# A change to a kernel

A Trainium2 kernel in Tile. Each change is traced through the code before it is run; then its result is given, and at the end why.

## The reference

~~~python
import jax, jax.numpy as jnp
from jax import lax
import numpy as np
D_MODEL = 1024
BATCH = 1
SEQ = 1024
DEPTH = 1
N_HEADS = 8
HEAD_DIM = 64
ATTN_WIDTH = N_HEADS * HEAD_DIM
IDX_HEADS = 8
IDX_DIM = 64
TOPK_MAX = 256
Q_BLOCK = 64
POOL_WIDTH = D_MODEL - ATTN_WIDTH
POOL_WINDOWS = (2, 4, 8, 16)
N_POOL_GROUPS = len(POOL_WINDOWS)
POOL_GROUP_DIM = POOL_WIDTH // N_POOL_GROUPS
D_FF = -(-8 * D_MODEL // (3 * 256)) * 256
ROPE_THETA = 10000.0
LN_EPS = 1e-5
ALPHA = (2.0 * DEPTH) ** 0.25
BETA = (8.0 * DEPTH) ** -0.25
N_MOD = 6
IN_SPLITS = (ATTN_WIDTH, ATTN_WIDTH, ATTN_WIDTH, POOL_WIDTH,
             IDX_HEADS * IDX_DIM, IDX_DIM, IDX_HEADS)
W_IN_COLS = sum(IN_SPLITS)
kernel_name = "hymba_dsa_pool_deepnorm_adaln"
def layer_norm(x, g, b):
    xf = x.astype(jnp.float32)
    mu = jnp.mean(xf, axis=-1, keepdims=True)
    var = jnp.mean(jnp.square(xf - mu), axis=-1, keepdims=True)
    y = (xf - mu) * lax.rsqrt(var + LN_EPS)
    return (y * g.astype(jnp.float32) + b.astype(jnp.float32)).astype(x.dtype)
def rope(x, pos):
    d = x.shape[-1]
    inv_freq = ROPE_THETA ** (-jnp.arange(0, d, 2, dtype=jnp.float32) / d)
    ang = pos[:, None] * inv_freq[None, :]
    cos = jnp.cos(ang)[None, :, None, :]
    sin = jnp.sin(ang)[None, :, None, :]
    xf = x.astype(jnp.float32)
    x1, x2 = jnp.split(xf, 2, axis=-1)
    out = jnp.concatenate([x1 * cos - x2 * sin, x2 * cos + x1 * sin], axis=-1)
    return out.astype(x.dtype)
def dsa_sparse_attention(q, k, v, iq, ik, iw):
    B, S = q.shape[0], q.shape[1]
    k_sel = min(TOPK_MAX, S // 4)
    nblk = S // Q_BLOCK
    pos_k = jnp.arange(S)
    ik_f = ik.astype(jnp.float32)
    def to_blocks(a):
        return a.reshape((B, nblk, Q_BLOCK) + a.shape[2:]).swapaxes(0, 1)
    def one_block(args):
        qb, iqb, iwb, t0 = args
        pos_q = t0 + jnp.arange(Q_BLOCK)
        causal = pos_k[None, :] <= pos_q[:, None]
        logits = jnp.einsum('bqhd,bsd->bqhs', iqb.astype(jnp.float32), ik_f) * (IDX_DIM ** -0.5)
        w = iwb.astype(jnp.float32) * (IDX_HEADS ** -0.5)
        score = jnp.einsum('bqh,bqhs->bqs', w, jax.nn.relu(logits))
        score = jnp.where(causal[None], score, -jnp.inf)
        _, idx = lax.top_k(score, k_sel)
        kg = jax.vmap(lambda kb, ib: kb[ib])(k, idx)
        vg = jax.vmap(lambda vb, ib: vb[ib])(v, idx)
        valid = idx <= pos_q[None, :, None]
        s = jnp.einsum('bqhd,bqkhd->bhqk', qb.astype(jnp.float32),
                       kg.astype(jnp.float32)) * (HEAD_DIM ** -0.5)
        s = jnp.where(valid[:, None], s, -jnp.inf)
        p = jax.nn.softmax(s, axis=-1)
        o = jnp.einsum('bhqk,bqkhd->bqhd', p, vg.astype(jnp.float32))
        return o.astype(q.dtype)
    starts = jnp.arange(nblk, dtype=jnp.int32) * Q_BLOCK
    out = lax.map(one_block, (to_blocks(q), to_blocks(iq), to_blocks(iw), starts))
    return out.swapaxes(0, 1).reshape(B, S, N_HEADS * HEAD_DIM)
def causal_multiscale_pool(u):
    B, S = u.shape[0], u.shape[1]
    ug = u.reshape(B, S, N_POOL_GROUPS, POOL_GROUP_DIM).astype(jnp.float32)
    cs = jnp.concatenate([jnp.zeros((B, 1, N_POOL_GROUPS, POOL_GROUP_DIM), jnp.float32),
                          jnp.cumsum(ug, axis=1)], axis=1)
    t = jnp.arange(S)
    outs = []
    for g, win in enumerate(POOL_WINDOWS):
        start = jnp.maximum(t + 1 - win, 0)
        sums = cs[:, t + 1, g] - cs[:, start, g]
        cnt = (t + 1 - start).astype(jnp.float32)
        outs.append(sums / cnt[None, :, None])
    pooled = jnp.stack(outs, axis=2)
    return (pooled - ug).astype(u.dtype)
def hybrid_mixer(h, w_in, w_pool, pool_scale, w_o):
    B, S = h.shape[0], h.shape[1]
    proj = h @ w_in
    offs = list(np.cumsum(IN_SPLITS)[:-1])
    q, k, v, u, iq, ik, iw = jnp.split(proj, offs, axis=-1)
    pos = jnp.arange(S, dtype=jnp.float32)
    q = rope(q.reshape(B, S, N_HEADS, HEAD_DIM), pos)
    k = rope(k.reshape(B, S, N_HEADS, HEAD_DIM), pos)
    v = v.reshape(B, S, N_HEADS, HEAD_DIM)
    iq = rope(iq.reshape(B, S, IDX_HEADS, IDX_DIM), pos)
    ik = rope(ik[:, :, None, :], pos)[:, :, 0, :]
    attn = dsa_sparse_attention(q, k, v, iq, ik, iw)
    pooled = causal_multiscale_pool(u)
    pool_out = jnp.einsum('bsgc,gcd->bsgd', pooled, w_pool).reshape(B, S, POOL_WIDTH) * pool_scale
    return jnp.concatenate([attn, pool_out], axis=-1) @ w_o
def swiglu(h, w_gate, w_up, w_down):
    return (jax.nn.silu(h @ w_gate) * (h @ w_up)) @ w_down
def setup_inputs(seed: int = 0) -> dict:
    key = jax.random.key(seed)
    ks = jax.random.split(key, 16)
    f32 = jnp.float32
    x = jax.random.normal(ks[0], (BATCH, SEQ, D_MODEL), f32)
    c = jax.random.normal(ks[1], (BATCH, D_MODEL), f32)
    w_mod = jax.random.normal(ks[2], (DEPTH, D_MODEL, N_MOD * D_MODEL), f32) * (0.5 * D_MODEL ** -0.5)
    b_mod = 0.02 * jax.random.normal(ks[3], (DEPTH, N_MOD * D_MODEL), f32)
    col_scale = np.concatenate([
        np.full(ATTN_WIDTH, 1.0), np.full(ATTN_WIDTH, 1.0),
        np.full(ATTN_WIDTH, BETA), np.full(POOL_WIDTH, BETA),
        np.full(IDX_HEADS * IDX_DIM, 1.0), np.full(IDX_DIM, 1.0), np.full(IDX_HEADS, 1.0)
    ]).astype(np.float32) * (D_MODEL ** -0.5)
    w_in = jax.random.normal(ks[4], (DEPTH, D_MODEL, W_IN_COLS), f32) * jnp.asarray(col_scale)
    w_pool = jax.random.normal(ks[5], (DEPTH, N_POOL_GROUPS, POOL_GROUP_DIM, POOL_GROUP_DIM), f32) * (POOL_GROUP_DIM ** -0.5)
    pool_scale = 1.0 + 0.1 * jax.random.normal(ks[6], (DEPTH, POOL_WIDTH), f32)
    w_o = jax.random.normal(ks[7], (DEPTH, D_MODEL, D_MODEL), f32) * (BETA * D_MODEL ** -0.5)
    ln1_g = 1.0 + 0.02 * jax.random.normal(ks[8], (DEPTH, D_MODEL), f32)
    ln1_b = 0.02 * jax.random.normal(ks[9], (DEPTH, D_MODEL), f32)
    w_gate = jax.random.normal(ks[10], (DEPTH, D_MODEL, D_FF), f32) * (D_MODEL ** -0.5)
    w_up = jax.random.normal(ks[11], (DEPTH, D_MODEL, D_FF), f32) * (BETA * D_MODEL ** -0.5)
    w_down = jax.random.normal(ks[12], (DEPTH, D_FF, D_MODEL), f32) * (BETA * D_FF ** -0.5)
    ln2_g = 1.0 + 0.02 * jax.random.normal(ks[13], (DEPTH, D_MODEL), f32)
    ln2_b = 0.02 * jax.random.normal(ks[14], (DEPTH, D_MODEL), f32)
    return {"x": x, "c": c, "w_mod": w_mod, "b_mod": b_mod, "w_in": w_in,
            "w_pool": w_pool, "pool_scale": pool_scale, "w_o": w_o,
            "ln1_g": ln1_g, "ln1_b": ln1_b, "w_gate": w_gate, "w_up": w_up,
            "w_down": w_down, "ln2_g": ln2_g, "ln2_b": ln2_b}
def reference(x, c, w_mod, b_mod, w_in, w_pool, pool_scale, w_o,
              ln1_g, ln1_b, w_gate, w_up, w_down, ln2_g, ln2_b):
    for l in range(DEPTH):
        mod = jax.nn.silu(c) @ w_mod[l] + b_mod[l]
        shift1, scale1, gate1, shift2, scale2, gate2 = [m[:, None, :] for m in jnp.split(mod, N_MOD, axis=-1)]
        h = x * (1.0 + scale1) + shift1
        mix = hybrid_mixer(h, w_in[l], w_pool[l], pool_scale[l], w_o[l])
        x = layer_norm(ALPHA * x + gate1 * mix, ln1_g[l], ln1_b[l])
        h = x * (1.0 + scale2) + shift2
        ffn = swiglu(h, w_gate[l], w_up[l], w_down[l])
        x = layer_norm(ALPHA * x + gate2 * ffn, ln2_g[l], ln2_b[l])
    return x
_drawn_inputs = setup_inputs
def setup_inputs(seed=0):
    import zlib
    import numpy as np
    out = dict(_drawn_inputs(seed))
    spreads = {}
    factors = {'b_mod': 8.0,
     'pool_scale': 8.0,
     'ln1_g': 8.841,
     'ln1_b': 8.357,
     'ln2_g': 7.54,
     'ln2_b': 7.87}
    for name, (base, spread) in spreads.items():
        noise = np.random.default_rng([zlib.crc32(name.encode()), seed]).standard_normal(out[name].shape)
        drawn = base * np.exp(spread * noise) if base else spread * noise
        out[name] = __import__('jax').numpy.asarray(drawn.astype(out[name].dtype))
    for name, factor in factors.items():
        out[name] = (out[name] * factor).astype(out[name].dtype)
    return out
~~~

## The kernel

This version passes the check below. Parts that the changes do not touch are left out, as marked.

~~~python
import math
from contextlib import ExitStack
import numpy as np
import concourse.bass as bass
import concourse.tile as tile
from concourse import mybir
from concourse.masks import make_identity
from concourse._compat import with_exitstack
F32 = mybir.dt.float32
F32R = mybir.dt.float32r
I32 = mybir.dt.int32
I16 = mybir.dt.int16
# ... lines 13 to 16 left out
P = 128
S = 1024
D = 1024
NT = S // P
KT = D // P
NH = 8
HD = 64
TOPK = 256
FF = 2816
NFP = FF // P // 2
ALPHA = 2.0 ** 0.25
LN_EPS = 1e-5
WINDOWS = (2, 4, 8, 16)
BIG = 1.0e30
NEG = -3.0e38
NOT_TAKEN = -(2.0 ** 100)
TILES_A = [[4, 3], [2]]
TILES_V = [7, 6, 5]
PIN = "VAG"
W_POOL = (1, 3)
AHEAD = 2
AHEAD_SMALL = 2
NORM = 2
NORM_SMALL = 2
STEP_ORDER = "SPNT"
COPY_N = 4
COPY_V = (0,)
START_A = 5
MODS = (8, 2)
Q_AT = ((1, 0), (2, 0))
WARM = 66
SLACK = {"V": 0.3, "A": 0.4}
# ... lines 49 to 57 stand in the diff
def f_(ap):
    return ap.bitcast(F32)
class Times:
    GRAIN = 64
    def __init__(self):
        self.sbuf = [np.zeros(4096), np.full(4096, " "), np.zeros(4096), np.full(4096, " ")]
        self.psum, self.prev = {}, {}
        self.dma = 0.0
        self.fill = None
    def place(self, ap):
        if ap.name in self.prev or ap.name in self.psum:
            p = self.psum.setdefault(ap.name, [np.zeros(2), np.full(2, " "), np.zeros(2), np.full(2, " ")])
            o = ap.offset % 1024
            return p, slice(o // 512, (o + ap.shape[-1] - 1) // 512 + 1) if len(ap.shape) == 2 else slice(0, 2)
        rng = getattr(ap.tensor, "manual_sbuf_range", None)
        if rng is None:
            return None
        es = {F32: 4, F32R: 4, I32: 4}.get(ap.dtype, 2)
        dims = list(ap.ap)
        lo = ap.offset % dims[0][0] if dims[0][0] else ap.offset
        hi = lo
        for st, n in dims[1:]:
            if st < 0:
                lo += st * (n - 1)
            else:
                hi += st * (n - 1)
        g = self.GRAIN
        return self.sbuf, slice((rng[0] + es * lo) // g, (rng[0] + es * hi) // g + 1)
    def ready(self, q, outs, ins):
        t = 0.0
        for aps, kinds in ((outs, (0, 2)), (ins, (0,))):
            for ap in aps:
                if (p := self.place(ap)) is not None:
# ... lines 91 to 96 left out
    def done(self, q, outs, ins, t):
        for aps, k in ((ins, 2), (outs, 0)):
            for ap in aps:
                if (p := self.place(ap)) is not None:
                    p[0][k][p[1]] = np.maximum(p[0][k][p[1]], t) if k else t
                    p[0][k + 1][p[1]] = q
class Queue:
    def __init__(self, tc, eng, name, pinned, times):
        self.tc, self.eng, self.name, self.pinned, self.times, self.t = tc, eng, name, pinned, times, 0.0
    def cost(self, op, out, k):
        n = 1
        for s_ in out.shape[1:]:
            n *= s_
        if self.name == "T":
# ... lines 111 to 113 left out
        if self.name == "G":
# ... lines 115 to 118 left out
    def __getattr__(self, op):
        f = getattr(self.eng, op)
        def call(*a, **k):
            tm = self.times
            aps = [x for x in list(a) + list(k.values()) if hasattr(x, "tensor")]
# ... lines 124 to 130 left out
            if tm.fill is not None:
# ... lines 132 to 148 left out
):
    nc = tc.nc
    pinned, times = set(), Times()
    V, A, G, T, SP = (Queue(tc, e, n, pinned, times) for e, n in
                      ((nc.vector, "V"), (nc.scalar, "A"), (nc.gpsimd, "G"), (nc.tensor, "T"), (nc.sync, "S")))
    area, at = {}, (nc.sbuf_base + 31) // 32 * 32
    for nm_, words in (("H", 16384), ("K", 8192), ("V", 8192), ("W", 8192), ("X", 8640), ("C", 1280),
                       ("R", 3072), ("G", 1024), ("T", 2048)):
        area[nm_] = at
# ... lines 158 to 161 left out
    def buf(where, off, n, name, dt=F32):
        return nc.alloc_sbuf_tensor_at(f"{name}_{where}{off}", [P, n], dt, offset=area[where] + 4 * off).ap()
    n_ps = [0]
    ps_ring = {"ps1": [], "ps2": []}
    def ps_tile(pool, tag, n, depth, nm):
# ... lines 167 to 170 left out
        ring.append(t[:, 0:n].name)
        return t
    def psA(nm="pa"):
        return ps_tile(ps1, "ps1", 512, 4, nm)
    def psB(nm="pb"):
        return ps_tile(ps2, "ps2", 1024, 2, nm)
    hT = [buf("H", k * 2048, 2048, "hT", F32R) for k in range(KT)]
    WS = [buf("W", k * 2048, 2048, "ws", F32R) for k in range(4)]
    RAW = [buf("R", i * 1024, 1024, "raw") for i in range(3)]
    GR = buf("G", 0, 1024, "gr")
# ... lines 181 to 183 left out
    def const(n):
        a = C[:, co[0] : co[0] + n]
        co[0] += n
        assert co[0] <= 768
# ... lines 188 to 195 left out
    G.memset(ones, 1.0)
    cmask = const(256)
    G.memset(cmask, 0.0)
    G.affine_select(cmask[:, 128:256], cmask[:, 128:256], pattern=[[-1, P]], compare_op=ALU.is_ge,
# ... lines 200 to 211 left out
    def split(dst, raw, n, lo_eng=None):
        A.activation(dst[:, 0:n], raw, AF.Copy)
        (lo_eng or V).tensor_tensor(dst[:, n : 2 * n], raw, f_(dst[:, 0:n]), ALU.subtract)
    def load_w(dst, src, lo_eng=None):
        raw = raw_slot()
        SP.dma_start(raw, src)
        split(dst, raw, 1024, lo_eng)
# ... lines 219 to 224 left out
    SPLITS = ((0, 0), (0, 1), (1, 0))
    def mm_k(ps, lhs, rhs, ks):
        for k in ks:
            for m, (a, b) in enumerate(SPLITS):
                T.matmul(ps, lhs(k, a), rhs(k, b), start=(k == 0 and m == 0), stop=(k == KT - 1 and m == 2))
# ... lines 230 to 239 left out
    warm = psA("warm")
    for _ in range(WARM):
        T.transpose(warm[:, 0:P], ident, ident)
    psq = {}
    pb0, pb1 = psB("iq"), psB("iq")
    psq[2], psq[3] = pb0[:, 0:512], pb0[:, 512:1024]
    psq[4], psq[5] = pb1[:, 0:512], pb1[:, 512:1024]
    psq[6] = psA("iq")
    psk = [psA("ik"), psA("ik")]
# ... lines 249 to 253 left out
    for j in range(KT):
# ... lines 255 to 273 left out
        V.tensor_tensor(hT[j][:, 1024:2048], xt, f_(hT[j][:, 0:1024]), ALU.subtract)
        if j % 2 == 0:
            split(WS[j // 2], raw_iq, 1024, G if j else V)
# ... lines 277 to 282 left out
    cs = GR
# ... lines 284 to 290 left out
    def rope(eng, dst, tmp, src, cosv, sinv):
        sv = src.rearrange("p n (two d) -> p n two d", two=2)
# ... lines 293 to 295 left out
        eng.tensor_tensor(dst, src, cosv, ALU.mult)
        eng.tensor_tensor(dst, dst, tmp, ALU.add)
# ... lines 298 to 310 left out
    def rope_pool(t, pp):
# ... lines 312 to 314 left out
        rope_tok(G, raw, ptmp, t)
        return raw
    def proj_pieces(t, w0=0):
        pp = psA("pj")
        def piece(k0):
            return lambda: mm_k(pp, lambda k, a: hh(k, a, t * P, P), lambda k, b: ww(k, b, 0, 512), [k0, k0 + 1])
        return pp, [piece(k0) for k0 in range(0, KT, 2)]
    q_spill = []
    raws = {}
    def q_evac(t, pp):
        q_spill.append((t, rope_pool(t, pp)))
    def q_flush(keep):
        while len(q_spill) > keep:
            t, raw = q_spill.pop(0)
# ... lines 329 to 336 left out
    MRING = [buf("T", 0, 1024, "modraw"), buf("T", 1024, 1024, "modraw"), buf("X", 6528, 1024, "modraw"),
# ... lines 338 to 342 left out
    def gate_acc(row, acc, ring, ahead):
        slots = []
        def load(k):
            if k < KT:
                wm = ring()
                SP.dma_start(wm, wmg_in[row, k])
                slots.append(wm)
# ... lines 350 to 365 left out
    def mods():
# ... lines 367 to 387 left out
        for k in range(3):
            wms.append(ring[(16 + k) % 3])
            SP.dma_start(wms[k], wmg_in[1, k])
        for k in range(KT):
# ... lines 392 to 395 left out
            if k + 3 < KT:
                wms.append(ring[(16 + k + 3) % 3])
# ... lines 398 to 401 left out
        for c in range(2):
            pm = psA("gt")
            cc = slice(c * 512, (c + 1) * 512)
            T.matmul(pm, ones, acc[:, cc], start=True, stop=True)
# ... lines 406 to 415 left out
    pk = [psA("ikt"), psA("ikt")]
    for t in range(NT):
        T.transpose(pk[t // 4][:, (t % 4) * 128 : (t % 4) * 128 + 72], ikst[0:72, t * P : (t + 1) * P], ident[0:72, 0:72])
# ... lines 419 to 423 left out
    for c in range(2):
# ... lines 425 to 427 left out
        V.tensor_scalar(wq8.rearrange("p (t h) -> p t h", h=8)[:, c * 4 : c * 4 + 4, :], pv[:, :, 64:72],
                        float(np.float32(8.0 ** -0.5)), None, ALU.mult)
    rope_tok(V, iq_raw(2), iqtmp, 2)
    for kp in range(3):
        split(WS[kp], raws[kp], 1024, V if kp == 1 else G)
# ... lines 433 to 438 left out
    for i in range(3, NT):
        rope_tok(G, iq_raw(i), ptmp, i)
    qpend = []
    pp, pcs = proj_pieces(0)
# ... lines 443 to 448 left out
    def q_transpose(src):
        pt = psA("qT")
        for pr in range(4):
            T.transpose(pt[:, pr * P : (pr + 1) * P], src[:, pr * P : (pr + 1) * P], ident)
        return pt
    def q_operands(pt, qa, ql):
# ... lines 455 to 461 left out
        V.tensor_tensor(lv[0:64], pv[0:64], f_(qv[0:64, :, 0, :]), ALU.subtract)
        V.tensor_tensor(lv[64:128], pv[64:128], f_(qv[64:128, :, 1, :]), ALU.subtract)
    def chunks(n):
        return [(c, min(512, n - c)) for c in range(0, n, 512)]
    def scores_pair(ps_e, ps_o, qa, ql, pr, kE, kO, n):
        for ps_, e, ks in ((ps_e, 0, kE), (ps_o, 1, kO)):
            for c0, w in chunks(n):
                T.matmul(ps_[:, c0 : c0 + w], qa[:, (2 * pr + e) * P : (2 * pr + e + 1) * P], ks[:, c0 : c0 + w],
                         start=True, stop=False)
        for c0, w in chunks(n):
            for ps_, e, ks in ((ps_e, 0, kE), (ps_o, 1, kO)):
                rows = slice(64 * e, 64 * e + 64)
                T.matmul(ps_[:, c0 : c0 + w], ql[rows, pr * P : (pr + 1) * P], ks[rows, c0 : c0 + w],
                         start=False, stop=True)
    pt2 = q_transpose(iq_raw(2))
    for c in range(2):
        pt = psA("ikT")
        for t in range(4):
            T.transpose(pt[0:64, t * P : (t + 1) * P], ikr[:, (c * 4 + t) * 64 : (c * 4 + t + 1) * 64], ident)
# ... lines 481 to 483 left out
        V.tensor_tensor(ikE[64:128, cc], pt[0:64, :], f_(ikE[0:64, cc]), ALU.subtract)
        V.tensor_tensor(ikO[0:64, cc], pt[0:64, :], f_(ikE[0:64, cc]), ALU.subtract)
# ... lines 486 to 490 left out
    qpend.append((0, pp))
# ... lines 492 to 495 left out
    assert o == 4224
# ... lines 497 to 504 left out
    kD = buf("T", 0, 960, "keysD")
    k4 = buf("T", 960, 320, "keys4")
    k5 = buf("T", 1280, 384, "keys5")
    junkA = buf("T", 1664, 384, "junkA").bitcast(BF16)
# ... lines 509 to 513 left out
    def bisect(tiles, cols, on_act):
# ... lines 515 to 523 left out
        w_ = lambda i: (i + 1) / 8
        for m, i in enumerate(tiles):
            yield "V", 1.13 * w_(i)
            V.tensor_scalar(trash(i), score(i), 0.0, 0.0, ALU.is_ge, ALU.add, accum_out=one(cntc, m))
        yield "V", 0.6
        V.tensor_scalar(pr, cntc, float(TOPK), None, ALU.is_ge)
        V.tensor_scalar(sg, pr, 2.0, -1.0, ALU.mult, ALU.add)
        V.tensor_scalar(flip, pr, 32768.0, -32768.0, ALU.mult, ALU.add)
        for m, i in enumerate(tiles):
            n = P * (i + 1)
            V.tensor_scalar(one(kp, m), one(pr, m), -float(2 * TOPK - 1 - n), -float(n - TOPK + 1), ALU.mult, ALU.add)
        for m, i in enumerate(tiles):
            yield "V", 1.1 * w_(i)
            hv = score(i).bitcast(I16).rearrange("p (n two) -> p n two", two=2)
            V.tensor_tensor(kv[i], hv[:, :, 1], one(flip, m).to_broadcast([P, P * (i + 1)]), ALU.bitwise_xor)
            if on_act:
                V.tensor_scalar(one(thr, m), one(kp, m), -2.0, -float(P * (i + 1)), ALU.mult, ALU.add)
        sum_w = sum(w_(i) for i in tiles)
        def search_v(bits, base, low):
            V.memset(cand, float(1 << (bits - 1)))
            for b in range(bits - 1, -1, -1):
                yield "V", 0.35 + 0.72 * sum_w
                for m, i in enumerate(tiles):
# ... lines 547 to 549 left out
                V.tensor_scalar(pr, cntc, 0.0, float(1 << b), ALU.is_ge, ALU.mult)
                off = -float(1 << (b - 1)) if b > 0 else -1.0
                V.scalar_tensor_tensor(cand, pr, off, cand, ALU.add, ALU.add)
        def search_a(bits, low):
            V.memset(cand, 0.5 - float(1 << (bits - 1)))
            for b in range(bits - 1, -1, -1):
# ... lines 556 to 561 left out
                if UPDATE == "V":
                    V.tensor_tensor(pr, cntc, thr, ALU.is_ge)
                    V.tensor_scalar(pr, pr, -float(1 << b), half, ALU.mult, ALU.add)
                    V.tensor_tensor(cand, cand, pr, ALU.add)
                else:
                    G.tensor_tensor(pr, cntc, thr, ALU.subtract)
                    G.tensor_scalar(pr, pr, 0.0, -float(1 << b), ALU.is_ge, ALU.mult)
                    G.tensor_scalar(pr, pr, half, 0.0, ALU.add, ALU.add)
                    G.tensor_tensor(cand, cand, pr, ALU.add)
# ... lines 571 to 574 left out
        for m, i in enumerate(tiles):
            yield "V", 1.8 * w_(i)
# ... lines 577 to 580 left out
            if on_act:
                V.tensor_scalar(one(thr, m), one(ng, m), -2.0, -float(P * (i + 1)), ALU.mult, ALU.add)
# ... lines 583 to 588 left out
        for m, i in enumerate(tiles):
            n = P * (i + 1)
            sc = score(i)
            T1 = one(M, m)
            eq, lt = kv[i].bitcast(BF16), trash(i)
            yield "V", 1.7 * w_(i) + 0.1
            V.tensor_scalar(eq, sc, T1, None, ALU.is_equal)
            V.tensor_scalar(lt, sc, T1, float(TOPK - n), ALU.is_lt, ALU.add, accum_out=one(ng, m))
            V.tensor_scalar(one(ng, m), one(ng, m), -0.5, None, ALU.add)
            yield "V", 1.6 * w_(i)
# ... lines 599 to 601 left out
            yield "V", 1.8 * w_(i)
# ... lines 603 to 606 left out
    queues = {"V": V, "A": A, "G": G}
    streams = []
    def open_stream(*a):
        pinned.update(PIN)
        b = bisect(*a)
        streams.append([T.t, next(b), b])
# ... lines 613 to 624 left out
    def need(i):
        while i not in biased:
            advance(min(streams, key=start))
    def fill(q, until):
        while True:
            todo = [st for st in streams if (st[1][0] == q.name and start(st) + st[1][1] <= until + SLACK.get(q.name, 0.0))
                    or (st[1][0] == "G" and start(st) < until)]
            if not todo:
                return
            advance(min(todo, key=start))
    n_rr = [0]
    qt = [1, None, []]
    def q_piece():
# ... lines 638 to 641 left out
        qt[2].pop(0)()
        if not qt[2]:
            qpend.append((qt[0], qt[1]))
            qt[0] += 1
    for i in range(2, NT):
        if i == START_A:
            for q, tiles in enumerate(TILES_A):
# ... lines 649 to 652 left out
        for pr in range(4):
            pe, po = psB("lg"), psB("lg")
# ... lines 655 to 671 left out
            if pr == 2 and qpend:
                q_flush(1)
                q_evac(*qpend.pop(0))
        dg = sc[:, n - P : n]
        G.affine_select(dg, dg, pattern=[[-1, P]], compare_op=ALU.is_ge, fill=NEG, base=0, channel_multiplier=1)
# ... lines 677 to 687 left out
    def u_mm(g, c):
        pp = psA("u")
# ... lines 690 to 692 left out
    def u_take(g, c, pp):
# ... lines 694 to 698 left out
        for s in range(g + 1):
            nxt = ub[via[s]]
            sh = 1 << s
            (G if s else V).tensor_tensor(nxt[:, 16:PADW], cur[:, 16:PADW], cur[:, 16 - sh : PADW - sh], ALU.add)
            cur = nxt
        G.tensor_tensor(cur[:, 16:32], cur[:, 16:32], cnt[:, g * 16 : (g + 1) * 16], ALU.mult)
        u_cur[g] = cur, own
    def u_split(g):
        cur, own = u_cur[g]
        V.scalar_tensor_tensor(cur[:, 16:PADW], cur[:, 16:PADW], 1.0 / WINDOWS[g], own[:, 16:PADW], ALU.mult, ALU.subtract)
        A.activation(phi, cur[:, 16:PADW], AF.Copy)
    def u_split2(g):
        cur, own = u_cur[g]
        V.tensor_tensor(plo, cur[:, 16:PADW], f_(phi), ALU.subtract)
    pouts = [buf("K", q * 1024, 1024, "pout") for q in range(2)]
    def u_pool(g):
        pout = pouts[g % 2]
        po = [psA("po"), psA("po")]
        for c in range(2):
            c0 = slice(c * 512, (c + 1) * 512)
            for n_, (wl, xs) in enumerate(((0, phi), (512, phi), (0, plo))):
                T.matmul(po[c], wps[:, wl + g * P : wl + (g + 1) * P], xs[:, c0], start=n_ == 0, stop=n_ == 2)
# ... lines 721 to 723 left out
    def k_transpose(t, raw):
        pt = psA("kT")
        for pr in range(4):
            T.transpose(pt[:, pr * P : (pr + 1) * P], raw[:, pr * P : (pr + 1) * P], ident)
# ... lines 728 to 731 left out
        V.tensor_tensor(kv[64:128, :, 0, :], pv[0:64], f_(kv[0:64, :, 0, :]), ALU.subtract)
        V.tensor_tensor(kv[0:64, :, 1, :], pv[64:128], f_(kv[64:128, :, 1, :]), ALU.subtract)
    def v_take(t, pp):
        A.activation(vst[t // 4][:, t % 4], v3(pp), AF.Copy)
    def gate_fin(dst, acc, row, base):
        SP.dma_start(base, bg_in[row : row + 1, :].to_broadcast([P, 1024]))
        for c in range(2):
            pm = psA("gt")
            cc = slice(c * 512, (c + 1) * 512)
            T.matmul(pm, ones, acc[:, cc], start=True, stop=True)
            V.tensor_tensor(dst[:, cc], base[:, cc], pm, ALU.add)
# ... lines 743 to 747 left out
    def w_split(kp):
        split(WS[kp], raws[kp], 1024, G if kp in W_POOL else V)
# ... lines 750 to 753 left out
    def at_(slot, f):
        late.setdefault(slot, []).append(f)
    while qt[2] or qt[0] < NT:
        q_piece()
    w_loads(wu_in)
    for i in range(4):
        G.memset(ub[i][:, 0:16], 0.0)
    for kp in range(4):
        w_split(kp)
    while qpend:
        q_flush(1)
        q_evac(*qpend.pop(0))
# ... lines 766 to 779 left out
    for n_, (kind, a, b) in enumerate(groups):
        if n_ in PAIRS:
            pb = psB("pair")
            held[n_], held[n_ + 1] = pb[:, 0:512], pb[:, 512:1024]
            pair = [(held[q_], u_f(*groups[q_][1:]) if kind == "u" else t_f(groups[q_][1])) for q_ in (n_, n_ + 1)]
# ... lines 785 to 788 left out
        else:
            held[n_] = psA("pj")
            (u_f(a, b) if kind == "u" else t_f(a))(held[n_], range(KT))
        pp = held[n_]
# ... lines 793 to 798 left out
        if kind == "u":
# ... lines 800 to 804 left out
        elif kind == "k":
# ... lines 806 to 809 left out
        if n_ == 20:
            at_(n_, lambda: gate_fin(GR, macc, 0, raw_slot()))
        for f in late.pop(n_, []):
# ... lines 813 to 821 left out
    ptb = [[buf("H", (2 * s_ + e) * 2048, 2048, "pT").rearrange("p (j q) -> p j q", j=8) for e in (0, 1)] for s_ in (0, 1)]
    smr = buf("H", 8192, 6144, "sm")
    qabh = buf("H", 14336, 1536, "qab", F32R)
    qabw = [buf("W", 2048 * i, 1536, "qab", F32R) for i in (0, 1)]
# ... lines 826 to 832 left out
    def q_make(i, raw, pt=None):
        b = qab[i]
        qops[i] = (b[:, 0:1024], b[:, 1024:1536])
        q_operands(pt if pt is not None else q_transpose(raw), *qops[i])
    for s_ in (last, last + 1):
        if s_ == last:
            qr = {i: q_load(i) for i in (7, 6)}
            qp = {i: q_transpose(qr[i]) for i in (7, 6)}
        for f in late.pop(s_, []):
            f()
    assert not late, late
# ... lines 844 to 850 left out
    def u_scores(u):
# ... lines 852 to 854 left out
        if n <= 512:
            both = psB("s")
            pse, pso = both[:, 0:512], both[:, 512:1024]
        else:
            pse, pso = psB("s"), psB("s")
        scores_pair(pse, pso, qa, ql, pr, kst[:, 2 * pr, :], kst[:, 2 * pr + 1, :], n)
        live[u] = [pse, pso]
    def u_exp(u):
# ... lines 863 to 869 left out
        for e, pp in enumerate(live[u]):
# ... lines 871 to 876 left out
            o_.append((sm, su))
        live[u] = o_, cols[:, 2:4]
    def u_norm(u):
        o_, sums = live[u]
        V.reciprocal(sums, sums)
        for sm, su in o_:
            G.tensor_scalar(sm, sm, su, 0.0, ALU.mult, ALU.add)
    n_cp = [0]
    def u_trans(u):
        g, pr, i = u
        for e, (sm, st) in enumerate(live.pop(u)[0]):
            for j0 in range(0, i + 1, 4):
                m = min(4, i + 1 - j0)
                pt = psA("pT")
                for j in range(m):
                    T.transpose(pt[:, j * P : (j + 1) * P], sm[:, (j0 + j) * P : (j0 + j + 1) * P], ident)
                pv = pt[:, 0 : m * P].rearrange("p (j q) -> p j q", q=P)
                q0 = (i % 2) * P
                dst = ptb[pr % 2][e][:, j0 : j0 + m, q0 : q0 + P]
                n_cp[0] += 1
                if n_cp[0] % COPY_N in COPY_V:
                    V.tensor_copy(dst, pv)
                else:
                    A.activation(dst, pv, AF.Copy)
    def pair_pv(g, pr):
        po = psA("o")
        J = 2 * g + 1
        for m, j in enumerate([0] + [J] + list(range(1, J))):
            q0 = P if j == J else 0
            for e in (0, 1):
                T.matmul(po[64 * e : 64 * e + 64, q0:256], vst[j // 4][:, j % 4, 2 * pr + e], ptb[pr % 2][e][:, j, q0:256],
                         start=(m == 0), stop=(m == J))
        return po
    def pair_cat(g, pr, po):
        ca = cat_slot(g)
        A.activation(ca[:, pr * 256 : (pr + 1) * 256], po[:, 0:256], AF.Copy)
        V.tensor_tensor(ca[:, 1024 + pr * 256 : 1024 + (pr + 1) * 256], po[:, 0:256], f_(ca[:, pr * 256 : (pr + 1) * 256]), ALU.subtract)
    HR = buf("H", 0, 28672, "hr", F32R)
    WO = [buf("V", 4096 + q * 2048, 2048, "wo", F32R) for q in (0, 1)] + [HR[:, 16384 + q * 2048 : 16384 + (q + 1) * 2048] for q in range(6)]
    wo_raw = {}
    def wo_load(k):
        wo_raw[k] = raw_slot()
        SP.dma_start(wo_raw[k], wo_in[k])
        G.tensor_tensor(wo_raw[k], wo_raw[k], GR, ALU.mult)
# ... lines 921 to 923 left out
    PLT0 = buf("T", 0, 2048, "plT", F32R).rearrange("p (a q t) -> p a q t", a=2, q=4)
# ... lines 925 to 928 left out
    def pool_split(q):
        r = pl_raw[q].rearrange("p (g t) -> p g t", t=256)
        for hi, lo, src in ((PLT0[:, 0, q], PLT0[:, 1, q], r[:, 0]),
                            (PLT[:, ::-1, 0, q], PLT[:, ::-1, 1, q], r[:, 1:4])):
            A.activation(hi, src, AF.Copy)
            V.tensor_tensor(lo, src, f_(hi), ALU.subtract)
# ... lines 935 to 940 left out
    for n_, u in enumerate(units):
        g, pr, i = u
        for step in STEP_ORDER:
            if step == "S":
                while nxt < nu and nxt <= n_ + (AHEAD if units[nxt][0] > 1 else AHEAD_SMALL):
# ... lines 946 to 948 left out
            elif step == "P" and i % 2 == 1 and n_ > 0:
                pair_cat(*units[n_ - 1][0:2], pair_pv(*units[n_ - 1][0:2]))
            elif step == "N":
                while nrm < nu and nrm <= n_ + (NORM if units[nrm][0] > 1 else NORM_SMALL):
                    u_norm(units[nrm])
                    nrm += 1
            elif step == "T":
# ... lines 956 to 970 left out
    while streams:
# ... lines 972 to 985 left out
    XR = [buf("X", t * 1024, 1024, "res") for t in range(NT)]
    ORDER = [7, 6, 5, 4, 3, 2, 1, 0]
    for t in ORDER:
        SP.dma_start(XR[t], x_in[t * P : (t + 1) * P, :])
# ... lines 990 to 996 left out
    def layer_norm_tile(z, parts=(0, 512, 1024), affine=None):
        c = stat_cols(32)
        v, y, a, nm, w, mv, st = c[:, 0:1], c[:, 1:2], c[:, 2:3], c[:, 3:4], c[:, 4:5], c[:, 6:8], c[:, 8 : 2 + 6 * len(parts)]
        for q, (lo, hi) in enumerate(zip(parts, parts[1:])):
# ... lines 1001 to 1009 left out
        if affine is None:
# ... lines 1011 to 1013 left out
        g, b, cols = affine
        for lo, hi in cols:
            V.scalar_tensor_tensor(z[:, lo:hi], z[:, lo:hi], mv[:, 0:1], g[:, lo:hi], ALU.subtract, ALU.mult)
        if len(cols) == 1:
            G.tensor_scalar(z, z, y, 0.0, ALU.mult, ALU.add)
            G.tensor_tensor(z, z, b, ALU.add)
# ... lines 1020 to 1022 left out
    def wo_mm(pp, t, k, c):
        for m, (a, b) in enumerate(SPLITS):
            T.matmul(pp, cat_op(k, a, t), WO[k][:, b * 1024 + c * 512 : b * 1024 + (c + 1) * 512],
                     start=(k == 0 and m == 0), stop=(k == KT - 1 and m == 2))
    def wo_evac(t, c, pp):
        z = XR[t][:, c * 512 : (c + 1) * 512]
        V.scalar_tensor_tensor(z, z, float(np.float32(ALPHA)), pp, ALU.mult, ALU.add)
    B11, T3, T2, B21, T1, T4, B22 = range(7)
    TOK = HR.rearrange("p (i b w) -> p i b w", b=7, w=1024)
    STAGE = [buf("W", g * 2048, 2048, "stage") for g in range(4)]
    def staged(i, b):
        s_, q = (0 if b in (B11, B21, B22, 7) else 1), {B11: 0, B21: 1, B22: 2, 7: 3, T1: 0, T2: 1, T3: 2, T4: 3}[b]
        return STAGE[(1 if i == 3 else 3) - s_][:, q * 512 : (q + 1) * 512]
    def region_t(t):
        z, i = XR[t], (7 - t) // 2
        for c in range(2):
            q = staged(i, (B11, B21, 7, B22)[2 * (t % 2) + c])
            pt = psA("xT")
            for k in range(4):
                T.transpose(pt[:, k * P : (k + 1) * P], z[:, (4 * c + k) * P : (4 * c + k + 1) * P], ident)
            for k in range(4):
                kk = 4 * c + k
                s_, b_ = h2c[:, kk : kk + 1], h2c[:, 8 + kk : 9 + kk]
                dst = q[:, k * P : (k + 1) * P]
                if c == 0 and t < 2:
                    V.tensor_scalar(dst, pt[:, k * P : (k + 1) * P], s_, b_, ALU.mult, ALU.add)
                else:
                    A.activation(dst, pt[:, k * P : (k + 1) * P], AF.Identity, bias=b_, scale=s_)
    def region_sums(i):
        f = lambda b: staged(i, b)
        q12 = f(7)
        V.tensor_tensor(f(T1), q12, f(B11), ALU.subtract)
        G.tensor_tensor(f(T3), f(B22), q12, ALU.subtract)
        V.tensor_tensor(f(T2), f(B22), f(T1), ALU.subtract)
        V.tensor_tensor(f(T4), f(B21), f(T2), ALU.subtract)
    def region_split(i):
        f = lambda b: staged(i, b)
# ... lines 1060 to 1089 stand in the diff
        if n < len(loads):
            kind, p = loads[n]
            SP.dma_start(raw_set(n), {"g": wg_in, "u": wup_in, "d": wd_in}[kind][p])
    def make_block():
        if pos["made"] == len(blocks):
            return
        n_set, w_, end = blocks[pos["made"]]
# ... lines 1097 to 1108 stand in the diff
            elif w_ == "S2":
                G.tensor_tensor(a11, a22, a11, ALU.subtract)
            elif w_ == "S1":
                G.tensor_tensor(a21, a21, a22, ALU.add)
            elif w_ == "S4":
                G.tensor_tensor(a12, a12, a11, ALU.subtract)
        split(dst, src, 512)
        if end and n_set:
            load_set(n_set + 2)
    def use_blocks(n):
        pos["used"] += n
        while pos["made"] < min(pos["used"] + LEAD, len(blocks)):
            make_block()
    def act_split(dst, s, j, eng):
        A.activation(dst[:, j], s[:, j], AF.Copy)
# ... lines 1124 to 1130 stand in the diff
        for k in range(4):
            for m, (x, y) in enumerate(SPLITS):
                T.matmul(pv, w_[:, x * 512 + k * P : x * 512 + (k + 1) * P], TOK[:, i0 : i0 + ni, b, y * 512 + k * P : y * 512 + (k + 1) * P],
                         start=(k == 0 and m == 0), stop=(k == 3 and m == 2))
        ta, tb, tc_, td = (x[:, j] for x in (GTMP if kind == "g" else UTMP + UTMP[0:1]))
        def out(q, val):
            if kind == "g":
                A.activation(val, val, AF.Silu)
# ... lines 1139 to 1145 stand in the diff
        elif n == 1:
            add(tb, ta)
        elif n == 2:
            add(tc_, ta)
            add(tb, tb)
        elif n == 3:
            add(ta, ta)
            out(0, ta)
        elif n == 4:
            add(td, tb)
            add(tc_, tc_)
            out(3, td)
        elif n == 5:
            add(tb, tb)
            out(2, tb)
        else:
            add(tc_, tc_)
            out(1, tc_)
    def gate_up(kind, act, after=None):
        for n in range(7):
            gu_step(kind, n, 0, 4, act)
            use_blocks(1)
            if after is not None:
                after(n)
    def act_op(q, lo, t):
        o = lo * 512 + (7 - t) // 2 * P
        return q[t % 2][:, o : o + P]
    first = {}
    pw = psB("wo")
    first[(7, 0)], first[(7, 1)] = pw[:, 0:512], pw[:, 512:1024]
    pw = psB("wo")
    first[(6, 0)], first[(6, 1)] = pw[:, 0:512], pw[:, 512:1024]
    first[(5, 0)], first[(5, 1)] = psA("wo"), psA("wo")
# ... lines 1179 to 1185 left out
    for t in (7, 6, 5):
        layer_norm_tile(XR[t])
    SP.dma_start(GR, ln_in[0:1, 0:1024].to_broadcast([P, 1024]))
# ... lines 1189 to 1191 left out
    for t in (4, 3, 2, 1, 0):
        if t == 4:
            ps_ = psA("wo"), psA("wo")
        else:
            pw = psB("wo")
            ps_ = pw[:, 0:512], pw[:, 512:1024]
        for c in range(2):
            for k in range(KT):
                wo_mm(ps_[c], t, k, c)
            for at in ((t, c), (t, c + 0.5)):
                if at in mid:
                    mid[at]()
        for c in range(2):
            wo_evac(t, c, ps_[c])
        layer_norm_tile(XR[t])
        if t == 2:
            load_set(0)
        if t == 1:
            make_block()
    for _ in range(4):
        make_block()
    region_split(2)
    lnb = buf("W", 5120, 1024, "lnb")
    SP.dma_start(lnb, ln_in[0:1, 1024:2048].to_broadcast([P, 1024]))
    for _ in range(2):
        make_block()
    load_set(1)
    for n in range(7):
        gu_step("g", n, 0, 2, None)
        if n == 1:
            region_t(1)
        if n == 5:
            region_t(0)
# ... lines 1225 to 1266 stand in the diff
    SP.dma_start(lnb2, ln_in[1:2, :].to_broadcast([P, 2048]))
    for t in ORDER:
        parts = (0, 512, 1024) if t != ORDER[-1] else (0, 512, 768, 1024)
        for c0, c1 in zip(parts, parts[1:]):
            c, n = c0 // 512, c1 - c0
            pp = psA("dn")[:, 0:n]
            for q in range(4):
                wd_ = block(pos["used"] + 4 * (q // 2) + 2 * c + q % 2)
                for m, (a, b) in enumerate(SPLITS):
                    T.matmul(pp, act_op(acts[2 * q : 2 * q + 2], a, t), wd_[:, b * 512 + c0 % 512 : b * 512 + c0 % 512 + n],
                             start=(q == 0 and m == 0), stop=(q == 3 and m == 2))
            z = XR[t][:, c0:c1]
            V.tensor_tensor(z, z, pp, ALU.add)
        z, g_, b_ = XR[t], lnb2[:, 0:1024], lnb2[:, 1024:2048]
        cols = [(0, 1024)]
        if t in ORDER[0:-LAST_V]:
            layer_norm_tile(z)
            G.tensor_tensor(z, z, g_, ALU.mult)
            G.tensor_tensor(z, z, b_, ALU.add)
        else:
            if t == ORDER[-1]:
                cols = [(0, 512), (512, 1024)]
            layer_norm_tile(z, parts, (g_, b_, cols))
        for lo, hi in cols:
            SP.dma_start(out[t * P : (t + 1) * P, lo:hi], z[:, lo:hi])
def host_layout(inputs):
    a = {k: np.asarray(v) for k, v in inputs.items()}
    f = np.ascontiguousarray
    x = a["x"][0]
    wmod = a["w_mod"][0].reshape(8, P, 6, 8, P)
    wmt = a["w_mod"][0].T.reshape(6, 8, P, D)
    bmod = a["b_mod"][0].reshape(6, 8, P)
    win = a["w_in"][0]
    pos = np.arange(S, dtype=np.float32)
    ex = (-np.arange(0, HD, 2, dtype=np.float32) / np.float32(HD)).astype(np.float64)
    inv = (10000.0 ** ex).astype(np.float32)
    ang = (pos[:, None] * inv[None, :]).astype(np.float64)
    cos, sin = np.cos(ang).astype(np.float32), np.sin(ang).astype(np.float32)
    cs = np.concatenate([cos, cos, -sin, sin], axis=1)
    cnt = np.ones((4, 16), np.float32)
    for g, w in enumerate(WINDOWS):
        for t in range(16):
            cnt[g, t] = np.float32(w) / np.float32(min(t + 1, w))
    gu = lambda w: f(w.reshape(8, P, NFP, 2, P).transpose(2, 1, 3, 0, 4).reshape(NFP, P, 2048))
    pair = lambda w: f(w.reshape(4, 2, P, 512).transpose(0, 2, 1, 3).reshape(4, P, 1024))
    return {
        "x": f(x),
        "xT": f(x.T.reshape(8, P, S)),
        "c": f(a["c"][0].reshape(8, P).T),
        "cs": f(cs.reshape(8, P, 128).transpose(1, 0, 2).reshape(P, 1024)),
        "cnt": f(np.broadcast_to(cnt.reshape(1, 64), (P, 64))),
        "crow": f(a["c"][0].reshape(1, D)),
        "wma": f(np.stack([wmt[1], wmt[0]], axis=2).reshape(8, P, 2048)),
        "wmc": f(wmt[3:5]),
        "wmg": f(np.stack([wmod[:, :, 2], wmod[:, :, 5]]).reshape(2, 8, P, 1024)),
        "bcol": f(np.concatenate([np.stack([bmod[1].T, bmod[0].T], axis=2).reshape(P, 16), bmod[3].T, bmod[4].T], axis=1)),
        "bg": f(np.stack([bmod[2].reshape(-1), bmod[5].reshape(-1)])),
# ... lines 1324 to 1330 left out
        "pscale": f(a["pool_scale"][0].reshape(4, P).T),
        "wo": f(a["w_o"][0].reshape(8, P, 1024)),
        "lncol": f(np.concatenate([a["ln1_g"][0].reshape(8, P).T, a["ln1_b"][0].reshape(8, P).T], axis=1)),
        "ln": f(np.stack([np.concatenate([a["ln1_g"][0], a["ln1_b"][0]]), np.concatenate([a["ln2_g"][0], a["ln2_b"][0]])])),
        "wg": gu(a["w_gate"][0]),
        "wup": gu(a["w_up"][0]),
        "wd": f(a["w_down"][0].reshape(NFP, 2, P, 1024).transpose(0, 2, 1, 3).reshape(NFP, P, 2048)),
# ... lines 1338 to 1340 left out
def kernel(**inputs):
# ... lines 1342 to 1348 left out
    for name in _INS:
        a = host[name]
        arrays[f"in_{name}_dram"] = a
        args.append(nc.dram_tensor(f"in_{name}_dram", a.shape, _mybir.dt.from_np(a.dtype), kind="ExternalInput").ap())
    args.append(nc.dram_tensor("out_0_dram", (S, D), _mybir.dt.float32, kind="ExternalOutput").ap())
# ... lines 1354 to 1357 left out
~~~

## The check

Each version is built for the chip and then run in the instruction-level simulator with its race detector on. The run must end, and the outputs must be finite and agree with the reference within bounds. A version can fail by a data race, a semaphore race, a deadlock, NaN or inf, wrong values, a read of memory that it has not written, or a refusal by the build. The simulator fills memory that was never written with NaN and refuses most reads of bytes that still belong to an earlier tile. Tile gives a tile its slot at its first write; tiles of one tag take their slots in the order in which the code first writes them, while other ready work may be reordered; a deadlock over slots is found when the kernel is built.

## Change 1, to the kernel above

~~~diff
--- before.py
+++ after.py
@@ -49,9 +49,10 @@
 SYNC = 0.06
 UPDATE = "G"
 POOL_AT = 3
-LEAD = 7
+LEAD = 4
 REGION_G = ((1, 2, 4, 5, 6), (1, 2, 4, 5, 6), (1, 2, 4, 6), (1, 2, 4, 6))
-ACT_G = (0, 2, 3)
+ACT_G = ("A12", "A22", "S3", "S4")
+DOWN_AT = "gdgdgdggdgdgdd"
 AFF_G = (7, 5, 3, 1)
 LAST_V = 2
 MID = ((3, 0), (3, 0.5), (3, 1), (2, 0), (2, 0.5), (2, 1), (1, 0), (0, 0))
@@ -1060,30 +1061,43 @@
         for b in (B11, T3, T2, B21, T1, T4, B22):
             A.activation(TOK[:, i, b, 0:512], f(b), AF.Copy)
             (G if b in REGION_G[i] else V).tensor_tensor(TOK[:, i, b, 512:1024], f(b), f_(TOK[:, i, b, 0:512]), ALU.subtract)
-    RING = [buf("R", 2048, 1024, "wblk", F32R), buf("V", 6144, 1024, "wblk", F32R), buf("V", 7168, 1024, "wblk", F32R)]
-    RING += [buf("T", q * 1024, 1024, "wblk", F32R) for q in range(2)] + [buf("W", 6144 + q * 1024, 1024, "wblk", F32R) for q in range(2)]
+    RING = [buf("V", 6144, 1024, "wblk", F32R), buf("V", 7168, 1024, "wblk", F32R)]
+    RING += [buf("T", q * 1024, 1024, "wblk", F32R) for q in range(2)]
     NRING = len(RING)
+    FIRST = [buf("R", 2048, 1024, "wblk", F32R)] + RING + [buf("W", 6144 + q * 1024, 1024, "wblk", F32R) for q in range(2)]
     SETS = [buf("R", 0, 2048, "wraw"), buf("W", 0, 2048, "wraw")]
-    ACTS = [buf("W", (4096, 5120, 2048, 3072)[q], 1024, "act", F32R) for q in range(4)]
+    ACTS = {"A11": buf("W", 4096, 1024, "act", F32R), "S4": buf("W", 5120, 1024, "act", F32R),
+            "A12": buf("W", 2048, 1024, "act", F32R), "A22": buf("W", 3072, 1024, "act", F32R),
+            "S1": buf("R", 2048, 1024, "act", F32R),
+            "S2": buf("W", 6144, 1024, "act", F32R), "S3": buf("W", 7168, 1024, "act", F32R)}
+    PLAIN = [ACTS[a_] for a_ in ("A11", "S1", "A12", "A22")]
     GTMP = [buf("V", 4096 + q * 512, 512, "gtmp") for q in range(4)]
     UTMP = [buf("X", 8192 + q * 512, 512, "utmp") for q in range(3)]
     STEPS = (("A11", B11), ("S3", T3), ("S2", T2), ("A12", B21), ("S1", T1), ("A22", T4), ("S4", B22))
+    DOWN = (("A11", "B11", True, (22,)), ("A12", "B21", False, (11,)), ("S1", "T1", True, (22,)), ("A22", "T4", False, (-21,)),
+            ("S3", "T3", True, (22,)), ("S4", "B22", False, (-12,)), ("S2", "T2", True, (22,)))
     loads, blocks = [], []
     for p in range(NFP):
+        sets = {}
         for kind in ("g", "d", "u"):
             if kind == "d" and not 1 <= p < NFP - 1:
                 continue
-            n_set = len(loads)
+            n_set = sets[kind] = len(loads)
             loads.append((kind, p - 1 if kind == "d" else p))
-            what = [(fi, c) for c in (0, 1) for fi in (0, 1)] if kind == "d" else [s_[0] for s_ in STEPS]
-            blocks += [(n_set, w_, w_ == what[-1]) for w_ in what]
+        names = {"g": [s_[0] for s_ in STEPS], "d": [d_[1] for d_ in DOWN], "u": [s_[0] for s_ in STEPS]}
+        for kind in (DOWN_AT if "d" in sets else "g" * 7) + "u" * 7:
+            w_ = names[kind].pop(0)
+            blocks.append((sets[kind], w_, not names[kind]))
     for p in (NFP - 2, NFP - 1):
         blocks += [(len(loads), (fi, c), fi * c == 1) for c in (0, 1) for fi in (0, 1)]
         loads.append(("d", p))
     pos = {"made": 0, "used": 0}
     def block(n):
-        return RING[n % NRING] if n + 1 < len(blocks) else last_block
-    last_block = TOK[:, 0, 4]
+        if n < 7:
+            return FIRST[n]
+        if n + 4 < len(blocks):
+            return RING[(n - 7) % NRING]
+        return TOK[:, 1, n + 4 - len(blocks)]
     def raw_set(n):
         return SETS[(n + 1) % 2 if n else 0]
     def load_set(n):
@@ -1097,12 +1111,27 @@
         dst = block(pos["made"])
         pos["made"] += 1
         r = raw_set(n_set)
+        a11, a12, a21, a22 = (r[:, q * 512 : (q + 1) * 512] for q in range(4))
         if loads[n_set][0] == "d":
-            fi, c = w_
-            src = r[:, fi * 1024 + c * 512 : fi * 1024 + (c + 1) * 512]
-            G.tensor_tensor(src, src, GR[:, c * 512 : (c + 1) * 512], ALU.mult)
+            gated = lambda x, c: G.tensor_tensor(x, x, GR[:, c * 512 : (c + 1) * 512], ALU.mult)
+            if type(w_) is tuple:
+                fi, c = w_
+                src = r[:, fi * 1024 + c * 512 : fi * 1024 + (c + 1) * 512]
+                gated(src, c)
+            else:
+                src = {"B11": a11, "B21": a21, "T1": a11, "T4": a21, "T3": a12, "B22": a22, "T2": a11}[w_]
+                if w_ in ("B11", "B21"):
+                    gated(src, 0)
+                elif w_ == "T1":
+                    gated(a12, 1)
+                    G.tensor_tensor(a11, a12, a11, ALU.subtract)
+                elif w_ == "T4":
+                    gated(a22, 1)
+                    G.tensor_tensor(a11, a22, a11, ALU.subtract)
+                    G.tensor_tensor(a21, a11, a21, ALU.subtract)
+                elif w_ == "T3":
+                    G.tensor_tensor(a12, a22, a12, ALU.subtract)
         else:
-            a11, a12, a21, a22 = (r[:, q * 512 : (q + 1) * 512] for q in range(4))
             src = {"A11": a11, "S3": a11, "S2": a11, "A12": a12, "S1": a21, "A22": a22, "S4": a12}[w_]
             if w_ == "S3":
                 G.tensor_tensor(a11, a11, a21, ALU.subtract)
@@ -1124,7 +1153,7 @@
         eng.tensor_tensor(dst[:, 512 + j.start : 512 + j.stop], s[:, j], f_(dst[:, j]), ALU.subtract)
     def gu_step(kind, n, i0, ni, act):
         b = STEPS[n][1]
-        w_ = RING[(pos["used"] + n) % NRING] if i0 + ni < 4 else RING[pos["used"] % NRING]
+        w_ = block(pos["used"] + (n if i0 + ni < 4 else 0))
         j = slice(i0 * P, (i0 + ni) * P)
         ps_ = psA("gu")[:, 0 : ni * P]
         pv = ps_.rearrange("p (i q) -> p i q", q=P)
@@ -1139,7 +1168,18 @@
             else:
                 s_ = GTMP[(0, 2, 1, 3)[q]]
                 V.tensor_tensor(s_[:, j], s_[:, j], val, ALU.mult)
-                act_split(act[q], s_, j, G if q in ACT_G else V)
+                if type(act) is list:
+                    act_split(act[q], s_, j, V if q == 1 else G)
+                elif q != 1:
+                    nm_ = {0: "A11", 2: "A12", 3: "A22"}[q]
+                    act_split(act[nm_], s_, j, G if nm_ in ACT_G else V)
+                else:
+                    g11, g12, g21, g22 = GTMP
+                    s1, s3, s2 = UTMP
+                    for nm_, dst, x, y, op in (("S1", s1, g21, g22, ALU.add), ("S3", s3, g11, g21, ALU.subtract),
+                                               ("S2", s2, s1, g11, ALU.subtract), ("S4", s1, s2, g12, ALU.subtract)):
+                        V.tensor_tensor(dst, x, y, op)
+                        act_split(act[nm_], dst, j, G if nm_ in ACT_G else V)
         add = lambda dst, x: V.tensor_tensor(dst, x, ps_, ALU.add)
         if n == 0:
             A.activation(ta, ps_, AF.Copy)
@@ -1225,42 +1265,62 @@
             region_sums(3)
             region_split(3)
     load_set(2)
+    def E(rc, i):
+        t = 7 - 2 * i if rc >= 20 else 6 - 2 * i
+        return XR[t][:, 0:512] if rc % 10 == 1 else XR[t][:, 512:1024]
     todo = list(ORDER)
     def affine(n=0):
         if todo:
             t = todo.pop(0)
             V.tensor_tensor(XR[t], XR[t], GR, ALU.mult)
             (G if t in AFF_G else V).tensor_tensor(XR[t], XR[t], lnb, ALU.add)
+            if t % 2 == 0:
+                for to in (12, 21):
+                    G.tensor_tensor(E(to, (7 - t) // 2), E(to, (7 - t) // 2), E(22, (7 - t) // 2), ALU.subtract)
             if not todo:
                 SP.dma_start(GR, g2_d.to_broadcast([P, 1024]))
     for n in range(7):
         gu_step("g", n, 2, 2, None)
         use_blocks(1)
-        if n % 2:
+        if n in (1, 3, 5, 6):
             affine()
-    gate_up("u", ACTS, lambda n: affine() if n < 5 else None)
-    def down(p):
-        for c in range(2):
-            wds = [RING[(pos["used"] + fi) % NRING] for fi in (0, 1)]
-            for t in ORDER:
-                pp = psA("dn")
-                for fi in (0, 1):
-                    for m, (a, b) in enumerate(SPLITS):
-                        T.matmul(pp, act_op(ACTS[2 * fi : 2 * fi + 2], a, t), wds[fi][:, b * 512 : (b + 1) * 512],
-                                 start=(fi == 0 and m == 0), stop=(fi == 1 and m == 2))
-                z = XR[t][:, c * 512 : (c + 1) * 512]
-                if p == 0:
-                    V.scalar_tensor_tensor(z, z, float(np.float32(ALPHA)), pp, ALU.mult, ALU.add)
-                else:
-                    V.tensor_tensor(z, z, pp, ALU.add)
-            use_blocks(2)
+    gate_up("u", ACTS, lambda n: affine())
+    assert not todo and pos["made"]
+    bank = {}
+    def down_step(p, n):
+        a_, w_, new, (to,) = DOWN[n]
+        wd_ = block(pos["used"])
+        if new:
+            pb = [psB("dn"), psB("dn")]
+            bank.update({i: pb[i // 2][:, (i % 2) * 512 : (i % 2 + 1) * 512] for i in range(4)})
+        for i in range(4):
+            for m, (a, b) in enumerate(SPLITS):
+                T.matmul(bank[i], ACTS[a_][:, a * 512 + i * P : a * 512 + (i + 1) * P], wd_[:, b * 512 : (b + 1) * 512],
+                         start=(new and m == 0), stop=(m == 2), skip_group_check=True)
+            z = E(abs(to), i)
+            op = ALU.add if to > 0 else ALU.subtract
+            if p == 0 and (n == 0 or not new):
+                V.scalar_tensor_tensor(z, z, float(np.float32(ALPHA)), bank[i], ALU.mult, op)
+            else:
+                V.tensor_tensor(z, z, bank[i], op)
+        use_blocks(1)
     for p in range(1, NFP - 1):
-        gate_up("g", None)
-        down(p - 1)
-        gate_up("u", ACTS)
+        n_g = n_d = 0
+        for kind in DOWN_AT:
+            if kind == "g":
+                gu_step("g", n_g, 0, 4, None)
+                use_blocks(1)
+                n_g += 1
+            else:
+                down_step(p - 1, n_d)
+                n_d += 1
+        gate_up("u", ACTS if p < NFP - 2 else PLAIN)
+    for i in range(4):
+        for to in (12, 21):
+            G.tensor_tensor(E(to, i), E(to, i), E(22, i), ALU.add)
     gate_up("g", None)
-    acts = ACTS + [TOK[:, 0, q] for q in range(4)]
-    gate_up("u", acts[4:8])
+    acts = PLAIN + [TOK[:, 0, q] for q in range(4)]
+    gate_up("u", acts[4:8], lambda n: make_block() if n >= 3 else None)
     while pos["made"] < len(blocks):
         make_block()
     lnb2 = raw_set(len(loads) - 2)
~~~

### Trace

1. The hunks in diff order.
 - `LEAD` 7→4, `ACT_G` by name, new `DOWN_AT`.
 - `RING` drops to four 1024-word buffers (V6144, V7168, T0, T1024). `FIRST` holds the seven earlier slots.
 - `ACTS` becomes a dict of seven buffers, `PLAIN` a list of four. `DOWN` lists seven products.
 - `blocks` interleaves g and d sets. `block(n)` gains three ranges.
 - `make_block` forms B11, B21, T1, T4, T3, B22, T2 in place in the raw set.
 - `gu_step` takes its weights through `block`, and `out` also makes S1 to S4.
 - `affine` subtracts E22 from E12 and E21. `down` becomes `down_step`, on two `psB` tiles.
 - The last up pass gets an `after` that calls `make_block()`.

2. Algebra of the weights. B11 gates a11 and B21 gates a21. T1 gates a12, then a11 = a12−a11. T4 gates a22, a11 = a22−T1 = T2, a21 = T2−B21. T3 sets a12 = a22−a12. B22 reads a22, T2 reads a11. Each quarter is gated once, with `c` 0 for a11, a21 and 1 for a12, a22. The host layout `transpose(0, 2, 1, 3)` puts fi in the high half, so the quarters match. No fault in the weights.

3. Algebra of the outputs. S1 = g21+g22, S3 = g11−g21, S2 = S1−g11, S4 = S2−g12. With `GTMP[(0, 2, 1, 3)[q]]`, GTMP[1] is q=2 (fi 1, even token) and GTMP[2] is q=1 (fi 0, odd token), as `act_op` reads them.
 E22 collects P1+P5+P7+P6. E11 gets P1+P2. E21 gets −(P5+P4), and adding E22 leaves P1+P6+P7−P4. E12 gets −(P7+P3'), and adding E22 leaves P1+P5+P6−P3', where P3' = S4·B22 carries the reversed sign. All four are right.
 At p = 0 the scale ALPHA falls once on each quarter, at n = 0, 1, 3, 5. The earlier `E(to) - E(22)` is undone by the closing adds.

4. Does an accumulation after a read hold in PSUM? n=0 starts with `start=(new and m == 0)`; V adds `bank[i]` to E22; n=1 runs with start False on the same bank. Each `bank[i]` is 512 fp32, one whole bank, so no other group's first matmul clears its bits in between. The Trainium skill's PSUM page allows a synchronised read of a partial sum in the middle of a group, and Tile orders the two engines on the bank. The suspicion falls.

5. Raw sets. p=1 has g=2 (SETS[1]), d=3 (SETS[0]), u=4. `DOWN_AT` has seven g and seven d, the last g at position 11 and the last d at 13. The end of g loads set 4 into SETS[1], the end of d loads set 5 into SETS[0], and u's end loads set 6 into SETS[1]. p=2 uses 5, 6, 7 with the parities swapped. The tail: g=29, u=30, d=31, 32. Every reload goes over an exhausted set.

6. First blocks. Seven are made before the first pass (1+4+2), so `block(pos["used"] + n)` for n = 0..6 finds FIRST[0..6]. In the second pass, used=4 makes block 7 in V6144 = FIRST[1], whose last reader was n=1. used=7 makes block 10 in T1024 = FIRST[4]. S1, S2 and S3 reuse R2048, W6144 and W7168, written at n=6 of the up pass, after those blocks were read.
 S4 lies on `lnb` (W5120). Affine runs four times in the gate pass and four times at n = 0..3 of up, so its reads precede S4.
 GR is reloaded at n=3; the first d block, index 15, is made at used=12, after n=4. Order kept.

7. UTMP reuse at n=6. `val` is UTMP[2], read by V into GTMP[2] before `s2` is written. `s1` is rewritten for S4 only after S1's split in program order, on the same tensor. Closed by the loop order in `out`.

8. Steady ring. Can the make-ahead overwrite a live block? After `gu_step` of block u, `use_blocks(1)` sets used=u+1 and makes up to index u+4, since `made < min(used + LEAD, ...)`. Block u+4 takes slot (u+4−7)%4, which is u's own slot, just read. For example, u=20: block 24 goes to RING[1], and block 20 was RING[1]. So live are u+1..u+4, exactly four, and the ring is full. Nothing beyond that may be made early.

9. The last up pass makes more than that: `gate_up("u", acts[4:8], lambda n: make_block() if n >= 3 else None)`. Block counts: p=0 gives 14, p=1..9 give 9·21=189, p=10 gives 14, the tail 8, in all 225. The last up pass uses 210..216, the tail is 217..224. `block` puts n<221 in the ring, so 217..220 are still ring blocks and only 221..224 lie in TOK[:,1,0..3].
 - Start: used=210, made=214.
 - n=0: block 210 read; made 215. n=1: made 216. n=2: made 217.
 - n=3: block 213 read (slot 206%4=2). `use_blocks` gives used=214, made=218; block 217 goes to slot 210%4=2, free. Then `after(3)` makes block 218, slot 211%4=3. Block 214 sits in slot 207%4=3, and its reader is step n=4.
 - n=4: `block(214)` returns RING[3], now holding down weights of block 218. `use_blocks` makes nothing, as made=219 equals used+4. `after(4)` makes 219 in slot 0, which is block 215's.
 - n=5: reads slot 0, the contents of 219. `after(5)` makes 220 in slot 1, block 216's.
 - n=6: reads slot 1, the contents of 220. `after(6)` makes 221 in TOK.

10. Is there any line that would defer the extra block? `gate_up` runs `gu_step`, `use_blocks(1)`, `after(n)` in that order, and `make_block` returns early only when `pos["made"] == len(blocks)`, which is 225 here. `dst = block(pos["made"])` has no check of `used`. The writes are the A copy and the subtraction in `split(dst, src, 512)`, placed before the next step's matmuls in program order on the same tensor, so Tile orders write before read. No race, no NaN: finite, wrong operands.

11. Effect. In p=10, S1·T1, A22·T4 and S4·B22 of the up projection are computed with gated down-weight blocks. Step n=4 adds into td, tb and tc_, so `out(3)`, `out(2)` and `out(1)` all take the wrong values: A22, A12 and A21 of 256 hidden features. Only A11, output at n=3, survives. These features are one eleventh of the hidden width, multiplied by silu gates over inputs widened by ln1_g. Far more than rounding reaches the outputs.

12. The remaining tail. Blocks 217..224 are distinct (slots 2, 3, 0, 1, then TOK[:,1,0..3]) and `pos["used"] + 4 * (q // 2) + 2 * c + q % 2` starts at 217. acts[4:8] in TOK[:,0,0..3] are written after B11, B21, T2 and T3 were read. No fault there.

13. Weighing. One fault is certain on every schedule: the early `make_block()` at n = 3, 4, 5 overwrites blocks 214, 215, 216 in a four-slot ring already full at LEAD 4. The accesses are ordered and the data are finite, so the forecast is a comparison failure with wrong values.

Verdict before the run: it gives wrong values (chance of passing: 4 in 100).

### Result

The version gave wrong values.

~~~text
output 0 (1, 1024, 1024): relative error 2.439e-01 (under 2e-2 is asked for); farthest at (0, 422, 396): -5.910501480102539 for 25.528915405273438
~~~

## Trying a fix

Steps 8 and 9 already found this fault. The relative error 2.439e-01, farthest at (0, 422, 396), is what remains when blocks 218, 219 and 220 overwrite 214, 215 and 216. The tail needs places outside the full ring; giving all eight blocks one keeps the early `make_block()` calls.

~~~diff
--- before.py
+++ after.py
@@ -1096,7 +1096,8 @@
         if n < 7:
             return FIRST[n]
-        if n + 4 < len(blocks):
+        tail = n + 8 - len(blocks)
+        if tail < 0:
             return RING[(n - 7) % NRING]
-        return TOK[:, 1, n + 4 - len(blocks)]
+        return TOK[:, 1 + tail // 4, tail % 4]
     def raw_set(n):
         return SETS[(n + 1) % 2 if n else 0]
~~~

Blocks 217 to 224 now lie in `TOK[:, 1, 0..3]` and `TOK[:, 2, 0..3]`. The first is made after step n = 3, which is the last reader of regions B11, T3, T2 and B21, and blocks 214 to 216 stay in the ring. `acts[4:8]` use row 0, so nothing overlaps and no space is added. The main risk is a second numerical fault that the large error hid; the printed Winograd sums and raw-set reloads check out, which makes a pass likely. Chance of passing: 88 in 100.

The patched version passed the check.

The run confirms that the overwrite of waiting blocks is gone and that no check fails any longer; the patched version was not run on a chip. The patch cures the fault and keeps `LEAD = 4`, the four-slot ring and the early calls. "The tail needs places outside the full ring" is too strong: without the callback, the failing version's placement is safe. Step n = 3 reads only B21; the other three regions were read earlier.

## Why change 1 failed

The deciding rule is the code's slot arithmetic: with four slots, block n+4 may be made only after the last read of block n. `block` checks nothing of this. Before the change `LEAD` was 7 on a seven-slot ring and the last up pass had no callback, so `use_blocks` kept the ring's blocks apart, and the last block had a place of its own, `last_block`. The program itself orders the wrong overwrite, so a chip would compute with the same wrong operands.

The trace in hindsight. Step 9 decided it, with step 8's finding that the ring is full; their block count and slots recount. Step 11's reach, three of four outputs for 256 of 2816 hidden features, recounts too.

One detail of step 11 is false: step n=4 does not add into `tb`. `add(td, tb)` has `td` as its destination, and n=4 changes `td` and `tc_`. `tb` is first spoiled at n=5 by `add(tb, tb)`, so `out(2)` is still wrong and the conclusion stands.

The patched version passes with the same weight and output algebra, mid-group PSUM reads and raw-set alternation, which agrees with steps 2 to 5 in the simulator. No second fault showed.

To carry over. When a ring of blocks has only as many slots as the make-ahead distance, recount every extra producer call: map each block made early to its slot and check that the slot's old block has already been read.
